# Rescheduling of the output-norm pieces, weight splits and filler matmuls around the HGRN2 input projection and the HGRN2 scan

A Trainium2 kernel in raw Bass, reviewed for correctness before it was run.

## The reference

~~~python
import jax, jax.numpy as jnp
from jax import lax
import numpy as np
D_MODEL = 1024
BATCH = 1
SEQ = 1024
DEPTH = 1
GDN_HEADS = 4
GDN_DK = 128
GDN_DV = 128
GDN_CONV = 4
GDN_CHUNK = 64
HG_HEADS = 4
HG_DF = 128
HG_DI = 128
HG_CHUNK = 16
N_BRANCH = 2
NORM_EPS = 1e-6
GDN_QK = GDN_HEADS * GDN_DK
GDN_V = GDN_HEADS * GDN_DV
HG_F = HG_HEADS * HG_DF
HG_I = HG_HEADS * HG_DI
SPLIT_SIZES = [2 * GDN_QK + GDN_V,
               GDN_HEADS,
               GDN_HEADS,
               GDN_V,
               HG_F,
               HG_F,
               HG_I,
               HG_I,
               N_BRANCH * D_MODEL]
IN_COLS = sum(SPLIT_SIZES)
SPLIT_IDX = [int(v) for v in np.cumsum(SPLIT_SIZES)[:-1]]
kernel_name = "hybrid_gdn_hgrn2_gated_merge"
def _rmsnorm(x, w):
    xf = x.astype(jnp.float32)
    y = xf * lax.rsqrt(jnp.mean(xf * xf, axis=-1, keepdims=True) + NORM_EPS)
    return (y * w.astype(jnp.float32)).astype(x.dtype)
def _l2norm(t):
    t = t.astype(jnp.float32)
    return t * lax.rsqrt(jnp.sum(t * t, axis=-1, keepdims=True) + NORM_EPS)
def _causal_depthwise_conv(x, w):
    k = w.shape[0]
    return lax.conv_general_dilated(
        x, w[:, None, :].astype(x.dtype), window_strides=(1,), padding=[(k - 1, 0)],
        dimension_numbers=("NWC", "WIO", "NWC"), feature_group_count=x.shape[-1])
def _masked_exp(diff, mask):
    return jnp.where(mask, jnp.exp(jnp.where(mask, diff, 0.0)), 0.0)
def _to_chunks(t, c):
    b, s, h = t.shape[:3]
    t = t.reshape((b, s // c, c, h) + t.shape[3:])
    return t.transpose((1, 0, 3, 2) + tuple(range(4, t.ndim)))
def _from_chunks(t):
    n, b, h, c = t.shape[:4]
    t = t.transpose((1, 0, 3, 2) + tuple(range(4, t.ndim)))
    return t.reshape((b, n * c, h) + t.shape[4:])
def _gated_delta_rule(q, k, v, g, beta):
    f32 = jnp.float32
    c = GDN_CHUNK
    dk, dv = q.shape[-1], v.shape[-1]
    q, k, v, g, beta = (_to_chunks(t.astype(f32), c) for t in (q, k, v, g, beta))
    G = jnp.cumsum(g, axis=-1)
    causal = jnp.tril(jnp.ones((c, c), bool))
    strict = jnp.tril(jnp.ones((c, c), bool), -1)
    L = _masked_exp(G[..., :, None] - G[..., None, :], causal)
    kb = k * beta[..., None]
    A = jnp.where(strict, jnp.einsum("nbhid,nbhjd->nbhij", kb, k) * L, 0.0)
    M = A + jnp.eye(c, dtype=f32)
    rhs = jnp.concatenate([v * beta[..., None], kb * jnp.exp(G)[..., None]], axis=-1)
    sol = lax.linalg.triangular_solve(M, rhs, left_side=True, lower=True, unit_diagonal=True)
    u, w = sol[..., :dv], sol[..., dv:]
    qs = q * (dk ** -0.5)
    a_qk = jnp.einsum("nbhid,nbhjd->nbhij", qs, k) * L
    qg = qs * jnp.exp(G)[..., None]
    kdec = k * jnp.exp(G[..., -1:] - G)[..., None]
    gl = jnp.exp(G[..., -1])
    def step(S, inp):
        u_c, w_c, qg_c, a_c, kd_c, gl_c = inp
        v_new = u_c - jnp.einsum("bhck,bhkv->bhcv", w_c, S)
        o = jnp.einsum("bhck,bhkv->bhcv", qg_c, S) + jnp.einsum("bhij,bhjv->bhiv", a_c, v_new)
        S = gl_c[..., None, None] * S + jnp.einsum("bhck,bhcv->bhkv", kd_c, v_new)
        return S, o
    S0 = jnp.zeros(q.shape[1:3] + (dk, dv), f32)
    _, o = lax.scan(step, S0, (u, w, qg, a_qk, kdec, gl))
    return _from_chunks(o)
def _hgrn2_chunked(q, k, v, log_f):
    f32 = jnp.float32
    c = HG_CHUNK
    q, k, v, log_f = (_to_chunks(t.astype(f32), c) for t in (q, k, v, log_f))
    G = jnp.cumsum(log_f, axis=-2)
    qg = q * jnp.exp(G)
    kdec = k * jnp.exp(G[..., -1:, :] - G)
    gl = jnp.exp(G[..., -1, :])
    causal = jnp.tril(jnp.ones((c, c), bool))[:, :, None]
    def step(S, inp):
        q_c, k_c, G_c, v_c, qg_c, kd_c, gl_c = inp
        D = _masked_exp(G_c[..., :, None, :] - G_c[..., None, :, :], causal)
        a = jnp.einsum("bhif,bhjf,bhijf->bhij", q_c, k_c, D)
        o = jnp.einsum("bhij,bhjv->bhiv", a, v_c) + jnp.einsum("bhcf,bhfv->bhcv", qg_c, S)
        S = gl_c[..., :, None] * S + jnp.einsum("bhcf,bhcv->bhfv", kd_c, v_c)
        return S, o
    S0 = jnp.zeros(q.shape[1:3] + (q.shape[-1], v.shape[-1]), f32)
    _, o = lax.scan(step, S0, (q, k, G, v, qg, kdec, gl))
    return _from_chunks(o)
def setup_inputs(seed: int = 0) -> dict:
    key = jax.random.key(seed)
    ks = jax.random.split(key, 12)
    f32 = jnp.float32
    x = jax.random.normal(ks[0], (BATCH, SEQ, D_MODEL), f32)
    norm_w = 1.0 + 0.02 * jax.random.normal(ks[1], (DEPTH, D_MODEL), f32)
    w_in = jax.random.normal(ks[2], (DEPTH, D_MODEL, IN_COLS), f32) * D_MODEL ** -0.5
    conv_w = jax.random.normal(ks[3], (DEPTH, GDN_CONV, 2 * GDN_QK + GDN_V), f32) * GDN_CONV ** -0.5
    a_log = jnp.log(jax.random.uniform(ks[4], (DEPTH, GDN_HEADS), f32, 1.0, 16.0))
    dt = jnp.exp(jax.random.uniform(ks[5], (DEPTH, GDN_HEADS), f32, np.log(1e-3), np.log(1e-1)))
    dt_bias = dt + jnp.log(-jnp.expm1(-dt))
    gdn_norm_w = 1.0 + 0.02 * jax.random.normal(ks[6], (DEPTH, GDN_DV), f32)
    hg_lb_logits = 0.1 * jax.random.normal(ks[7], (DEPTH, HG_F), f32)
    hg_norm_w = 1.0 + 0.02 * jax.random.normal(ks[8], (DEPTH, HG_DI), f32)
    w_branch = jax.random.normal(ks[9], (DEPTH, N_BRANCH, GDN_V, D_MODEL), f32) * GDN_V ** -0.5
    w_out = jax.random.normal(ks[10], (DEPTH, D_MODEL, D_MODEL), f32) * D_MODEL ** -0.5
    final_norm_w = 1.0 + 0.02 * jax.random.normal(ks[11], (D_MODEL,), f32)
    return {"x": x, "norm_w": norm_w, "w_in": w_in, "conv_w": conv_w, "a_log": a_log,
            "dt_bias": dt_bias, "gdn_norm_w": gdn_norm_w, "hg_lb_logits": hg_lb_logits,
            "hg_norm_w": hg_norm_w, "w_branch": w_branch, "w_out": w_out,
            "final_norm_w": final_norm_w}
def reference(x, norm_w, w_in, conv_w, a_log, dt_bias, gdn_norm_w, hg_lb_logits,
              hg_norm_w, w_branch, w_out, final_norm_w):
    f32 = jnp.float32
    b, s, _ = x.shape
    lb_p = jax.nn.softmax(hg_lb_logits.astype(f32), axis=0)
    lower_bounds = jnp.cumsum(lb_p, axis=0) - lb_p[0]
    h = x
    for l in range(DEPTH):
        xn = _rmsnorm(h, norm_w[l])
        proj = jnp.einsum("bsd,dc->bsc", xn, w_in[l])
        qkv, a_in, b_in, z_a, hq, hf, hi, z_b, gate = jnp.split(proj, SPLIT_IDX, axis=-1)
        qkv = jax.nn.silu(_causal_depthwise_conv(qkv, conv_w[l]))
        q, k, v = jnp.split(qkv, [GDN_QK, 2 * GDN_QK], axis=-1)
        q = _l2norm(q.reshape(b, s, GDN_HEADS, GDN_DK))
        k = _l2norm(k.reshape(b, s, GDN_HEADS, GDN_DK))
        v = v.reshape(b, s, GDN_HEADS, GDN_DV)
        g = -jnp.exp(a_log[l].astype(f32)) * jax.nn.softplus(a_in.astype(f32) + dt_bias[l].astype(f32))
        beta = jax.nn.sigmoid(b_in.astype(f32))
        o_a = _gated_delta_rule(q, k, v, g, beta)
        y_a = _rmsnorm(o_a, gdn_norm_w[l]) * jax.nn.silu(z_a.astype(f32).reshape(b, s, GDN_HEADS, GDN_DV))
        y_a = y_a.reshape(b, s, GDN_V).astype(x.dtype)
        lb = lower_bounds[l].reshape(HG_HEADS, HG_DF)
        f_logit = hf.astype(f32).reshape(b, s, HG_HEADS, HG_DF)
        f_gate = lb + (1.0 - lb) * jax.nn.sigmoid(f_logit)
        log_f = jnp.log(f_gate)
        k_h = (1.0 - lb) * jax.nn.sigmoid(-f_logit)
        o_b = _hgrn2_chunked(hq.reshape(b, s, HG_HEADS, HG_DF), k_h,
                             hi.reshape(b, s, HG_HEADS, HG_DI), log_f)
        y_b = _rmsnorm(o_b, hg_norm_w[l]) * jax.nn.silu(z_b.astype(f32).reshape(b, s, HG_HEADS, HG_DI))
        y_b = y_b.reshape(b, s, HG_I).astype(x.dtype)
        gate_a, gate_b = jnp.split(gate, 2, axis=-1)
        merged = (jax.nn.sigmoid(gate_a) * jnp.einsum("bsw,wd->bsd", y_a, w_branch[l, 0])
                  + jax.nn.sigmoid(gate_b) * jnp.einsum("bsw,wd->bsd", y_b, w_branch[l, 1]))
        h = h + jnp.einsum("bsd,de->bse", merged, w_out[l])
    return _rmsnorm(h, final_norm_w)
_drawn_inputs = setup_inputs
def setup_inputs(seed=0):
    import zlib
    import numpy as np
    out = dict(_drawn_inputs(seed))
    spreads = {}
    factors = {'norm_w': 3.095, 'gdn_norm_w': 8.0, 'hg_norm_w': 8.0, 'final_norm_w': 2.827}
    for name, (base, spread) in spreads.items():
        noise = np.random.default_rng([zlib.crc32(name.encode()), seed]).standard_normal(out[name].shape)
        drawn = base * np.exp(spread * noise) if base else spread * noise
        out[name] = __import__('jax').numpy.asarray(drawn.astype(out[name].dtype))
    for name, factor in factors.items():
        out[name] = (out[name] * factor).astype(out[name].dtype)
    return out
~~~

## The kernel before

This version passed the check below.

Parts that the change does not touch are left out, as marked.

~~~python
from contextlib import ExitStack
import concourse.bass as bass
from concourse import mybir
F32 = mybir.dt.float32
F32R = mybir.dt.float32r
I32 = mybir.dt.int32
ALU = mybir.AluOpType
ACT = mybir.ActivationFunctionType
P = 128
TOK = 1024
DM = 1024
NT = TOK // P
KS = DM // P
H = 4
HALF = 512
EPS = 1e-6
LV = 7
QSCALE = float(P) ** -0.5
MM = 3 * KS
S_AB, S_QKV, S_HQF, S_HI, S_ZA, S_ZB, S_MERGE = 0, 1, 13, 21, 25, 29, 33
S_OUT = S_MERGE + 3 * KS
NS = S_OUT + KS
RING = 3
# ... lines 24 to 30 left out
ALL_GROUPS = first_group(S_OUT)
def bass_hybrid_gdn_hgrn2(nc, xT, xtok, w_tiles, params, fnorm, consts, out):
    with ExitStack() as ctx:
# ... lines 34 to 44 left out
        def sem(name):
            return ctx.enter_context(nc.semaphore(name))
# ... lines 47 to 64 left out
        nw, cw = prm[:, 0:KS], prm[:, 8:56].rearrange("p (c j) -> p c j", j=4)
        gnw, hnw, lbl = prm[:, 56:57], prm[:, 57:58], prm[:, 58:62]
        alog, dtb = prm[0:H, 62:63], prm[0:H, 63:64]
        eps, one = col[:, 0:1], col[:, 1:2]
# ... lines 69 to 73 left out
        SLOT = 3 * HALF * 4
        X = place("X", [P, 9, 3 * HALF], F32, arena)
# ... lines 76 to 92 left out
        AT = sb("AT", [P, H, P])
        QK = sb("QK", [P, H, P])
# ... lines 95 to 98 left out
        T = sb("T", [P, H, P])
        TT = sb("TT", [P, H, P])
        X0 = sb("X0", [P, HALF])
        vnew = sb("vnew", [P, H, P])
        S = sb("S", [P, H, P])
        U = [sb(f"U{i}", [P, H, P]) for i in range(1, LV)]
# ... lines 105 to 108 left out
        hst = [sb(f"hst{i}", [P, HALF]) for i in range(2)]
        nrm = [sb(f"nrm{i}", [P, HALF]) for i in range(4)]
        sb = stack(w3b)
        HA = sb("HA", [P, H, P])
        kdt = sb("kdt", [P, H, P])
        HS = sb("HS", [P, H, P])
        TOT = sb("TOT", [P, H * P])
        KR1, FF1 = sb("KR1", [P, H, P]), sb("FF1", [P, H, P])
        assert w3b[0] >= w3[0]
        QP = [sb(f"QP{i}", [P, H, P]) for i in range(2)]
        KR = [sb("KR0", [P, H, P]), KR1]
        FF = [sb("FF0", [P, H, P]), FF1]
# ... lines 121 to 135 left out
        B = [ctx.enter_context(nc.psum_tensor(f"bank{i}", [P, HALF], F32)) for i in range(8)]
# ... lines 137 to 159 left out
        kd_ready = sem("kd_ready")
        ks_done, x0_done, tx_done, vn_done = sem("ks_done"), sem("x0_done"), sem("tx_done"), sem("vn_done")
        o_done, su_done, s_ready, oa_out = sem("o_done"), sem("su_done"), sem("s_ready"), sem("oa_out")
        hi_turned, hi_out = sem("hi_turned"), sem("hi_out")
        o_sq, o_ss, o_rs, o_nrm = sem("o_sq"), sem("o_ss"), sem("o_rs"), sem("o_nrm")
        hf_sig, hf_f, hk_lb, qf_done = sem("hf_sig"), sem("hf_f"), sem("hk_lb"), sem("qf_done")
        hd_psum, hl_psum, q_upd, k_upd = sem("hd_psum"), sem("hl_psum"), sem("q_upd"), sem("k_upd")
        hd_done, ha_done, tot_done = sem("hd_done"), sem("ha_done"), sem("tot_done")
        hk_turned, hk_out, ho_done, hs_done, hs_ready, ob_out = (
            sem("hk_turned"), sem("hk_out"), sem("ho_done"), sem("hs_done"), sem("hs_ready"), sem("ob_out"))
        z_sig, z_y = sem("z_sig"), sem("z_y")
        y_hi, y_lo = sem("y_hi"), sem("y_lo")
        g_sig, m_done = sem("g_sig"), sem("m_done")
        m_hi, m_lo = sem("m_hi"), sem("m_lo")
        out_done, h_res, h_rs, h_out = sem("out_done"), sem("h_res"), sem("h_rs"), sem("h_out")
        stored = sem("stored")
        def rows(t):
            return slice(P * t, P * (t + 1))
        def qkv(t):
            return X[:, t + 1, :].rearrange("p (c n) -> p c n", n=P)
        def blocks(ap, s):
            return ap.rearrange("p h (b e s) -> p (h b) e s", e=2, s=s)
        def packed(ap, s):
            return ap.rearrange("p (b s) -> p b s", s=s)
        def even_odd(ap, s):
            return ap.rearrange("p h (b e s) -> p h b e s", e=2, s=s)
        def mask(m, s):
            return m.rearrange("p (b s) -> p b s", s=s)[:, None, :, :].broadcast_to([P, 2, 64 // s, s])
        def pair(g):
            return slice(2 * g, 2 * g + 2)
        def by_head(ap):
            return ap[:, :, None].broadcast_to([P, H, P])
        def totals(lv, t, g=None):
            if lv == 0:
                tot = FF[t % 2][:].rearrange("p h n -> p (h n)")
            else:
                at = sum(H * P >> i for i in range(1, lv))
                tot = TOT[:, at:at + (H * P >> lv)]
            if g is not None:
                n = 2 * P >> lv
                tot = tot[:, n * g:n * (g + 1)]
            return tot.rearrange("p (b e) -> p b e", e=2)
        def level(t, lv, g):
            return (t * (LV - 1) + lv - 1) * 2 + g + 1
        def turned(t, lv, g):
            return (t * (LV - 2) + lv - 1) * 2 + g + 1
        def hlevel(t, lv, g):
            return (t * LV + lv) * 2 + g + 1
        def out_of_bank(eng, g):
            eng.wait_ge(acc_out[g % 2], g // 2 + 1)
        def leave(eng):
            eng.drain().then_inc(phase, 1)
        def enter(eng, n):
            eng.wait_ge(phase, 4 * n)
        def wout(k):
            if k < RING:
                i = (S_OUT + k) % RING
                return [w[i][:].rearrange("p k n -> p (k n)") for w in (whi, wlo)]
            return wohi[:, k, :], wolo[:, k, :]
        block = ctx.enter_context(nc.Block())
        @block.sync
        def _(sp):
            def load_w(s):
                if s >= 2:
                    sp.wait_ge(w_hi, s - 1)
                    sp.wait_ge(w_lo, s - 1)
                sp.dma_start(wraw[s % 2][:].rearrange("p k n -> p (k n)"), w_tiles[s]).then_inc(s_w[s % 2], 16)
            sp.dma_start(prm[:], params).then_inc(s_prm, 16)
            sp.dma_start(xraw[:, 0, :], xT[0:P, :]).then_inc(s_x[0], 16)
            load_w(0)
            for k in range(1, KS):
                sp.dma_start(xraw[:, k, :], xT[P * k:P * (k + 1), :]).then_inc(s_x[k], 16)
                if k == 4:
                    load_w(1)
            sp.dma_start(cst[:], consts).then_inc(s_cst, 16)
            for s in range(2, NS):
                load_w(s)
            sp.wait_ge(acc_done, ALL_GROUPS)
            sp.wait_ge(m_done, 2 * KS)
            for t in range(NT):
                sp.dma_start(hres[t][:], xtok[rows(t), :]).then_inc(s_res[t], 16)
            sp.wait_ge(m_hi, KS)
            sp.wait_ge(m_lo, KS)
            sp.dma_start(fnw[:], fnorm).then_inc(s_fn, 16)
            for t in range(NT):
                sp.wait_ge(h_out, t + 1)
                sp.dma_start(out[rows(t), :], hres[t][:]).then_inc(stored, 16)
            sp.wait_ge(stored, 16 * NT)
        @block.tensor
        def _(pe):
            def gemm(s, n0=0, n1=2 * MM):
                for n in range(n0, n1):
                    half, m = divmod(n, MM)
                    k, term = divmod(m, 3)
                    g = first_group(s) + half
                    if n == 0:
                        pe.wait_ge(w_hi, s + 1)
                        pe.wait_ge(w_lo, s + 1)
                    if m == 0 and s > S_QKV:
                        pe.wait_ge(acc_out[g % 2], g // 2)
                    w = wlo if term == 2 else whi
                    x = xlo if term == 1 else xhi
                    mm = nc.tensor.matmul(B[g % 2][:], w[s % RING][:, k, :], x[:, k, HALF * half:HALF * (half + 1)],
                                          start=(m == 0), stop=(m == MM - 1))
                    if m == MM - 1:
                        mm.then_inc(acc_done, 1)
            def square_sums(src, banks):
                for i, b in enumerate(banks):
                    mm = nc.tensor.matmul(B[b][:], ones[:], src[:, i, :], start=True, stop=True)
                return mm
# ... lines 270 to 291 left out
            for k in range(KS):
                pe.wait_ge(x_hi, k + 1)
                pe.wait_ge(x_lo, k + 1)
                for half in range(2):
# ... lines 296 to 301 left out
                    if k == KS - 1:
                        mm.then_inc(acc_done, 1)
            gemm(S_QKV, 0, 30)
            for half in range(2):
                pe.wait_ge(sq_added, KS - 1 + half)
                nc.tensor.matmul(B[2 + half][:], ones[:], sqa[:, HALF * half:HALF * (half + 1)],
                                 start=True, stop=True).then_inc(ss_done, 1)
            gemm(S_QKV, 30)
            for s in range(S_QKV + 1, S_HQF):
                for half in range(2):
                    gemm(s, MM * half, MM * (half + 1))
                    if s == S_QKV + 2 * H + 2 and half == 0:
                        norm_sums(0)
# ... lines 315 to 323 left out
            fed = [0] * NT
            def fill(t, n, upto=2 * MM):
                n = min(n, upto - fed[t])
                gemm(S_HQF + t, fed[t], fed[t] + n)
                fed[t] += n
            def new_values(t):
# ... lines 330 to 335 left out
            def outputs(t):
# ... lines 337 to 348 left out
                mm.then_inc(su_done, 1)
            fill(0, 12)
            for t in range(NT):
                last = t == NT - 1
                upto = 2 * MM - (14 if last else 0)
                if t:
                    new_values(t - 1)
# ... lines 356 to 367 left out
                mm.then_inc(kv_turned, 1)
                fill(t, 3)
                if t:
                    outputs(t - 1)
                fill(t, 6, upto)
                pe.wait_ge(tt_first, t + 1)
                pe.wait_ge(qk_ready, t + 1)
                for h in range(H):
                    mm = nc.tensor.transpose(B[6][:, P * h:P * (h + 1)], TT[:, h, :], ident)
                mm.then_inc(tt_turned, 1)
                fill(t, 3, upto)
                for lv in range(1, LV):
                    s = 1 << lv
                    for g in range(2):
# ... lines 382 to 390 left out
                        if lv > 1:
                            if lv == 2 and g == 0:
                                pe.wait_ge(s_ready, t + 1)
                            if lv == 3 and g == 0 and not last:
                                pe.wait_ge(gcs_out, t + 2)
                            if lv == 2 and g == 1 and not last:
                                pe.wait_ge(rs_done, 2 * t + 3)
                            for i in range(2):
                                mm = nc.tensor.transpose(B[3 + g][:, P * i:P * (i + 1)], T[:, 2 * g + i, :], ident)
                            mm.then_inc(tt_psum, 1)
                        fill(t, 1, upto)
                    for g in range(2):
                        pe.wait_ge(u_ready, level(t, lv, g))
                        if lv > 1:
                            pe.wait_ge(tt_ready, turned(t, lv - 1, g))
                        for i in range(2):
                            h = 2 * g + i
                            dst = packed(B[6 + g][:, 128 + 64 * i:128 + 64 * (i + 1)], s)
                            if lv < LV - 1:
                                mm = nc.tensor.matmul(dst, TT[:, h, :], blocks(U[lv - 1][:, h:h + 1, :], s)[:, :, 0, :],
                                                      start=True, stop=True)
                            else:
                                mm = nc.tensor.matmul(dst, U[lv - 1][:, h, :], blocks(TT[:, h:h + 1, :], s)[:, :, 1, :],
                                                      start=True, stop=True)
                        mm.then_inc(t_psum, 1)
                        fill(t, 2, upto)
                    if lv == 1 and not last:
                        norm_sums(t + 1)
                    if lv == 2 and not last:
                        decay_sums(t + 1)
                    if lv == 4:
                        pe.wait_ge(kg_done, 2 * (t + 1))
                        pe.wait_ge(s_ready, t + 1)
                        if last:
                            pe.wait_ge(kd_ready, t + 1)
                        else:
                            pe.wait_ge(rs_done, 2 * (t + 2))
                        for h in range(H):
                            mm = nc.tensor.matmul(B[2][:, P * h:P * (h + 1)], qkv(t)[:, H + h, :], S[:, h, :],
                                                  start=True, stop=True)
                        mm.then_inc(ks_done, 1)
                fill(t, 2 * MM, upto)
            fill(NT - 1, 2)
            new_values(NT - 1)
            fill(NT - 1, 6)
            outputs(NT - 1)
            fill(NT - 1, 2 * MM)
            leave(pe)
            def output_squares(n):
                pe.wait_ge(o_sq, n + 1)
                nc.tensor.matmul(B[4 + n % 4][:], ones[:], nrm[n % 4][:], start=True, stop=True).then_inc(o_ss, 1)
            for u in range(NT):
                gemm(S_HI + u // 2, MM * (u % 2), MM * (u % 2) + 20)
                output_squares(u)
                gemm(S_HI + u // 2, MM * (u % 2) + 20, MM * (u % 2) + 24)
                if u >= 1:
                    turn_hi = u - 1
                    out_of_bank(pe, 2 * S_HI + turn_hi)
                    if turn_hi:
                        pe.wait_ge(hi_out, turn_hi)
                    for i in range(4):
                        mm = nc.tensor.transpose(B[2][:, P * i:P * (i + 1)], hst[turn_hi % 2][:, P * i:P * (i + 1)],
                                                 ident)
                    mm.then_inc(hi_turned, 1)
            gemm(S_ZA, 0, 12)
            out_of_bank(pe, 2 * S_HI + NT - 1)
            pe.wait_ge(hi_out, NT - 1)
            for i in range(4):
                mm = nc.tensor.transpose(B[2][:, P * i:P * (i + 1)], hst[(NT - 1) % 2][:, P * i:P * (i + 1)], ident)
            mm.then_inc(hi_turned, 1)
            leave(pe)
            for t in range(NT):
                fed = [MM * (t % 2) + (12 if t == 0 else 0)]
                def fill(n):
                    n = min(n, MM * (t % 2 + 1) - fed[0])
                    gemm(S_ZA + t // 2, fed[0], fed[0] + n)
                    fed[0] += n
                KRt, QPt = KR[t % 2], QP[t % 2]
                pe.wait_ge(hk_lb, t + 1)
                if t:
                    pe.wait_ge(ob_out, t)
                else:
                    pe.wait_ge(hi_out, NT)
                for h in range(H):
                    mm = nc.tensor.matmul(B[6][:, P * h:P * (h + 1)], KRt[:, h, :], X[:, h, P * t:P * (t + 1)],
                                          start=True, stop=True)
                mm.then_inc(hd_psum, 1)
                fill(1)
                for lv in range(LV):
                    s = 1 << lv
                    for g in range(2):
                        if lv == 0:
                            pe.wait_ge(qf_done, t + 1)
                        else:
                            pe.wait_ge(q_upd, hlevel(t, lv - 1, g))
                            pe.wait_ge(k_upd, hlevel(t, lv - 1, g))
                        if lv >= 2:
                            pe.wait_ge(ha_done, hlevel(t, lv - 2, g))
                        for i in range(2):
                            h = 2 * g + i
                            mm = nc.tensor.matmul(packed(B[2 + 2 * g + lv % 2][:, 64 * i:64 * (i + 1)], s),
                                                  KRt[:, h, :], blocks(QPt[:, h:h + 1, :], s)[:, :, 1, :],
                                                  start=True, stop=True)
                        mm.then_inc(hl_psum, 1)
                        fill(1 + (lv % 2))
                pe.wait_ge(k_upd, hlevel(t, LV - 1, 1))
                pe.wait_ge(hs_ready, t + 1)
                for h in range(H):
                    mm = nc.tensor.transpose(B[7][:, P * h:P * (h + 1)], KRt[:, h, :], ident)
                mm.then_inc(hk_turned, 1)
                fill(1)
                pe.wait_ge(q_upd, hlevel(t, LV - 1, 1))
                pe.wait_ge(ha_done, hlevel(t, LV - 1, 1))
                for h in range(H):
                    nc.tensor.matmul(B[6][:, P * h:P * (h + 1)], HS[:, h, :], QPt[:, h, :], start=True, stop=False)
                    mm = nc.tensor.matmul(B[6][:, P * h:P * (h + 1)], hitok[:, t, h, :], HA[:, h, :],
                                          start=False, stop=True)
                mm.then_inc(ho_done, 1)
                pe.wait_ge(hk_out, t + 1)
                for h in range(H):
                    mm = nc.tensor.matmul(B[7][:, P * h:P * (h + 1)], kdt[:, h, :], hitok[:, t, h, :],
                                          start=True, stop=True)
                mm.then_inc(hs_done, 1)
                fill(24)
            leave(pe)
            for u in range(NT):
                if u < 2:
                    for i in range(4):
                        gemm(S_ZB, MM * u + (0, 10, 17, 21)[i], MM * u + (10, 17, 21, 24)[i])
                        output_squares(NT + 4 * u + i)
                else:
                    gemm(S_ZB + u // 2, MM * (u % 2), MM * (u % 2 + 1))
            leave(pe)
            for d in range(KS):
                gemm(S_MERGE + 3 * d)
                gemm(S_MERGE + 3 * d + 1)
                s = S_MERGE + 3 * d + 2
                pe.wait_ge(w_hi, s + 1)
                pe.wait_ge(w_lo, s + 1)
                if d == 0:
                    pe.wait_ge(y_hi, 2 * H)
                    pe.wait_ge(y_lo, 2 * H)
                for half in range(2):
                    part = slice(HALF * half, HALF * (half + 1))
                    for br in range(2):
                        g = first_group(s) + 2 * half + br
                        pe.wait_ge(acc_out[g % 2], g // 2)
                        for h in range(H):
                            for term in range(3):
                                w = wlo if term == 2 else whi
                                y = ylo if term == 1 else yhi
                                mm = nc.tensor.matmul(B[g % 2][:], w[s % RING][:, H * br + h, :], y[br][:, h, part],
                                                      start=(h == 0 and term == 0),
                                                      stop=(h == H - 1 and term == 2))
                        mm.then_inc(acc_done, 1)
# ... lines 546 to 580 left out
        def _(act):
            def link(ins, n=[0]):
                n[0] += 1
                ins.then_inc(astep, 1)
                act.wait_ge(astep, n[0])
            def split_hi(s):
                split_waits(act, s)
                nc.scalar.activation(split_target(s)[0], wraw[s % 2][:], ACT.Identity).then_inc(w_hi, 1)
# ... lines 589 to 595 left out
            for k in range(KS):
                act.wait_ge(s_x[k], 16)
                nc.scalar.activation(xhi[:, k, :], xraw[:, k, :], ACT.Identity, scale=nw[:, k:k + 1]).then_inc(x_hi, 1)
                if k == 0:
                    split_hi(0)
                elif k % 2 == 0:
                    square_x(k // 2 - 1)
            split_hi(1)
            for k in range(KS // 2 - 1, KS):
                square_x(k)
# ... lines 606 to 612 left out
            nc.scalar.activation(lbe, lbe, ACT.Exp).then_inc(ab_act, 1)
            split_hi(2)
            def squares(t):
                if t:
# ... lines 617 to 635 left out
            for u in range(2 * (S_HQF - S_QKV)):
# ... lines 637 to 644 left out
                if half:
                    split_hi(S_QKV + c + 2)
                if u == 4:
                    act.wait_ge(ab_row, 2)
# ... lines 649 to 669 left out
            for t in range(NT + 1):
# ... lines 671 to 673 left out
                if t:
                    act.wait_ge(o_done, t)
                    nc.scalar.activation(X[:, t - 1, 2 * HALF:3 * HALF], B[5][:], ACT.Identity).then_inc(oa_out, 1)
                if t < NT:
                    act.wait_ge(tt_turned, t + 1)
                    nc.scalar.activation(T[:].rearrange("p h n -> p (h n)"), B[6][:], ACT.Identity).then_inc(t_first, 1)
                if t < NT - 1:
                    squares(t + 1)
                for lv in range(1, LV - 1 if t < NT else 1):
                    if lv == 1 and t < NT - 1:
                        norm(t + 1, 1)
                    turned_t(t, lv)
                    if lv == 1 and t < NT - 1:
                        norm(t + 1, 0)
                    if lv == 3:
                        split_hi(S_HQF + t + 2)
                    if lv == 4 and t < NT - 1:
                        decays(t + 1)
            leave(act)
            enter(act, 2)
            def out_squares(n):
                if n >= 4:
                    act.wait_ge(o_nrm, n - 3)
                u = n - NT
                src = X[:, n, 2 * HALF:3 * HALF] if n < NT else X[:, u // 2, HALF * (u % 2):HALF * (u % 2 + 1)]
                nc.scalar.activation(nrm[n % 4][:], src, ACT.Square).then_inc(o_sq, 1)
            def out_rms(n):
                act.wait_ge(o_ss, n + 1)
                r = nrm[n % 4][:]
                link(nc.scalar.activation(r, B[4 + n % 4][:], ACT.Ln, bias=eps, scale=1.0 / P))
                nc.scalar.activation(r, r, ACT.Exp, scale=-0.5).then_inc(o_rs, 1)
            def hi_copy(u):
                act.wait_ge(hi_turned, u + 1)
                c, half = divmod(u, 2)
                nc.scalar.activation(hitok[:, 4 * half:4 * half + 4, c, :],
                                     B[2][:].rearrange("p (t n) -> p t n", n=P), ACT.Identity).then_inc(hi_out, 1)
            def forget(t):
                tile = X[:, 4:8, P * t:P * (t + 1)]
                if t >= 2:
                    act.wait_ge(hk_turned, t - 1)
                nc.scalar.activation(FF[t % 2][:], tile, ACT.Sigmoid).then_inc(hf_sig, 1)
                nc.scalar.activation(KR[t % 2][:], tile, ACT.Sigmoid, scale=-1.0).then_inc(hf_sig, 1)
                act.wait_ge(hf_sig, 2 * (t + 1))
                for h in range(H):
                    f = FF[t % 2][:, h, :]
                    ins = nc.scalar.activation(f, f, ACT.Identity, bias=lb[:, h:h + 1], scale=omlb[:, h:h + 1])
                ins.then_inc(hf_f, 1)
            for n in range(2):
                out_squares(n)
            for u in range(NT):
                out_rms(u)
                if u + 2 < NT:
                    out_squares(u + 2)
                if u % 2:
                    split_hi(S_HI + u // 2 + 2)
                if u:
                    hi_copy(u - 1)
            forget(0)
            hi_copy(NT - 1)
            leave(act)
            enter(act, 3)
            def z_gate(u):
                out_of_bank(act, 2 * S_ZA + u)
                nc.scalar.activation(sg[u % 2][:], zr[u % 2][:], ACT.Sigmoid).then_inc(z_sig, 1)
            for t in range(NT):
                if t < NT - 1:
                    forget(t + 1)
                if t:
                    z_gate(t - 1)
                if t % 2:
                    split_hi(S_ZA + t // 2 + 2)
                act.wait_ge(hk_turned, t + 1)
                nc.scalar.activation(kdt[:].rearrange("p h n -> p (h n)"), B[7][:], ACT.Identity).then_inc(hk_out, 1)
                act.wait_ge(ho_done, t + 1)
                nc.scalar.activation(X[:, 0:4, P * t:P * (t + 1)], B[6][:].rearrange("p (h n) -> p h n", n=P),
                                     ACT.Identity).then_inc(ob_out, 1)
            act.wait_ge(hs_ready, NT + 1)
            act.wait_ge(ob_out, NT)
            for n in range(2):
                out_squares(NT + n)
            z_gate(NT - 1)
            leave(act)
            enter(act, 4)
            nc.scalar.preload_act_table_set("natural_log_exp_and_others")
            for n in range(NT):
                out_rms(NT + n)
                if n + 2 < NT:
                    out_squares(NT + n + 2)
                if n % 4 == 3:
                    split_hi(S_ZB + n // 4 + 2)
            for u in range(NT):
                z_gate(NT + u)
                if u in (3, 5):
                    split_hi(S_ZB + u // 2 + 3)
            leave(act)
            enter(act, 5)
            for h in range(H):
                nc.scalar.activation(yhi[0][:, h, :].rearrange("p (t n) -> p t n", n=P),
                                     X[:, 0:NT, 2 * HALF + P * h:2 * HALF + P * (h + 1)], ACT.Identity).then_inc(y_hi, 1)
            act.wait_ge(y_lo, H)
            for h in range(H):
                nc.scalar.activation(yhi[1][:, h, :], X[:, h, 0:TOK], ACT.Identity).then_inc(y_hi, 1)
            for d in range(KS):
                for r in range(2):
                    for half in range(2):
                        out_of_bank(act, first_group(S_MERGE + 3 * d + r) + half)
                        buf = (gateb if r else merged[d])[:, HALF * half:HALF * (half + 1)]
                        nc.scalar.activation(buf, buf, ACT.Sigmoid).then_inc(g_sig, 1)
                    split_hi(S_MERGE + 3 * d + r + 2)
                if d < KS - 1:
                    split_hi(S_MERGE + 3 * d + 4)
            act.wait_ge(acc_done, first_group(S_OUT - 1))
            for k in range(KS):
                act.wait_ge(m_done, 2 * (k + 1))
                nc.scalar.activation(xhi[:, k, :], merged[k][:], ACT.Identity).then_inc(m_hi, 1)
                if k == 3:
                    split_hi(S_OUT + 1)
            for k in range(2, KS):
                split_hi(S_OUT + k)
            nc.scalar.preload_act_table_set("natural_log_exp_and_others")
            for t in range(NT):
# ... lines 795 to 799 left out
        def _(pool):
# ... lines 801 to 836 left out
            for u in range(NT):
                if u % 2:
                    split_lo(S_HI + u // 2 + 2)
            complement(0)
            leave(pool)
            enter(pool, 3)
            nc.gpsimd.memset(HS[:], 0.0).then_inc(hs_ready, 1)
            def z_apply(u):
# ... lines 845 to 854 left out
                if u >= NT:
                    pool.wait_ge(o_nrm, u + 1)
                nc.gpsimd.tensor_tensor(o, o, z3, ALU.mult).then_inc(z_y, 1)
            for t in range(NT):
# ... lines 859 to 889 left out
        def _(dve):
            V = nc.vector
# ... lines 892 to 1036 left out
                dve.wait_ge(kdc_done, t + 1)
                V.tensor_tensor(kdec[:], B[2][:].rearrange("p (h n) -> p h n", n=P), by_head(kdc),
                                ALU.mult).then_inc(kd_ready, 1)
                for lv in range(1, LV):
                    s = 1 << lv
                    if t == 0 and lv == 1:
                        dve.wait_ge(s_ready, 1)
                    for g in range(2):
                        dve.wait_ge(u_psum, level(t, lv, g))
                        V.tensor_tensor(even_odd(U[lv - 1][:, pair(g), :], s)[:, :, :, 0, :],
                                        B[6 + g][:, 0:128].rearrange("p (h b s) -> p h b s", h=2, s=s),
                                        mask(inv_mask[:, lv - 1, :], s), ALU.mult).then_inc(u_ready, 1)
                    for g in range(2):
                        dve.wait_ge(t_psum, level(t, lv, g))
                        if lv < LV - 1:
                            part = blocks(T[:, pair(g), :], s)[:, :, 0, :]
                        else:
                            part = blocks(TT[:, pair(g), :], s)[:, :, 1, :]
                        V.tensor_tensor(part, packed(B[6 + g][:, 128:256], s), part, ALU.add).then_inc(t_ready, 1)
                    if t < NT - 1:
                        if lv == 2:
                            differences(t + 1, (0, 1), False)
                        if lv == 3:
                            differences(t + 1, (2, 3), True)
                            norm_k(t + 1)
                        if lv == 4:
                            norm_q(t + 1)
                    if lv == 4:
                        take(2 * (S_HQF + t), X[:, t, 0:HALF])
                    if lv == 5:
                        dve.wait_ge(ks_done, t + 1)
                        dve.wait_ge(v_out, t + 1)
                        V.tensor_tensor(X0[:], vtok[:], B[2][:], ALU.subtract).then_inc(x0_done, 1)
                if t < NT - 1:
                    take(2 * (S_HQF + t) + 1, X[:, t, HALF:TOK])
            new_values(NT - 1)
            new_state(NT - 1)
            take(2 * (S_HQF + NT - 1) + 1, X[:, NT - 1, HALF:TOK])
            leave(dve)
            enter(dve, 2)
            def queries(t):
                if t >= 2:
                    dve.wait_ge(ho_done, t - 1)
                dve.wait_ge(hf_f, t + 1)
                V.tensor_tensor(QP[t % 2][:], X[:, 0:H, P * t:P * (t + 1)], FF[t % 2][:],
                                ALU.mult).then_inc(qf_done, 1)
            for u in range(NT):
                if u >= 2:
                    dve.wait_ge(hi_turned, u - 1)
                take(2 * S_HI + u, hst[u % 2][:])
                dve.wait_ge(o_rs, u + 1)
                o = X[:, u, 2 * HALF:3 * HALF]
                V.scalar_tensor_tensor(out=o, in0=o, scalar=gnw, in1=nrm[u % 4][:], op0=ALU.mult,
                                       op1=ALU.mult).then_inc(o_nrm, 1)
            queries(0)
            leave(dve)
            enter(dve, 3)
            def take_z(u):
                if u >= 2:
                    dve.wait_ge(z_y, u - 1)
                take(2 * S_ZA + u, zr[u % 2][:])
            def new_hstate(t, heads):
                dve.wait_ge(hs_done, t + 1)
                for h in heads:
                    ins = V.scalar_tensor_tensor(out=HS[:, h, :], in0=HS[:, h, :], scalar=TOT[:, 504 + h:505 + h],
                                                 in1=B[7][:, P * h:P * (h + 1)], op0=ALU.mult, op1=ALU.add)
                if H - 1 in heads:
                    ins.then_inc(hs_ready, 1)
            for t in range(NT):
                dve.wait_ge(hd_psum, t + 1)
                V.tensor_tensor(HA[:], B[6][:].rearrange("p (h n) -> p h n", n=P),
                                ident[:, None, :].broadcast_to([P, H, P]), ALU.mult).then_inc(hd_done, 1)
                for lv in range(LV):
                    s = 1 << lv
                    if lv:
                        dve.wait_ge(tot_done, LV * t + lv)
                    tot = totals(lv, t)
                    if lv == LV - 1:
                        dst = TOT[:, 504:508]
                    else:
                        dst = totals(lv + 1, t).rearrange("p b e -> p (b e)")
                    V.tensor_tensor(dst, tot[:, :, 0], tot[:, :, 1], ALU.mult).then_inc(tot_done, 1)
                    for g in range(2):
                        dve.wait_ge(hl_psum, hlevel(t, lv, g))
                        q_odd = blocks(QP[t % 2][:, pair(g), :], s)[:, :, 1, :]
                        V.tensor_tensor(q_odd, q_odd, totals(lv, t, g)[:, :, 0:1].broadcast_to([P, 128 // s, s]),
                                        ALU.mult).then_inc(q_upd, 1)
                    for g in range(2):
                        if lv:
                            dve.wait_ge(ha_done, hlevel(t, lv - 1, g))
                        else:
                            dve.wait_ge(hd_done, t + 1)
                        V.copy_predicated(even_odd(HA[:, pair(g), :], s)[:, :, :, 1, :],
                                          mask(hg_mask[:, lv, :].bitcast(I32), s),
                                          B[2 + 2 * g + lv % 2][:, 0:128].rearrange("p (h b s) -> p h b s", h=2, s=s)
                                          ).then_inc(ha_done, 1)
                    if lv in (1, 2) and t:
                        new_hstate(t - 1, range(2 * lv - 2, 2 * lv))
                    if lv == 4 and t < NT - 1:
                        queries(t + 1)
                    if lv == 5 and t:
                        take_z(t - 1)
            new_hstate(NT - 1, range(H))
            take_z(NT - 1)
            leave(dve)
            enter(dve, 4)
            for u in range(NT):
                take_z(NT + u)
                for n in range(4 * u, min(4 * u + 4, NT)):
                    dve.wait_ge(o_rs, NT + n + 1)
                    o = X[:, n // 2, HALF * (n % 2):HALF * (n % 2 + 1)]
                    V.scalar_tensor_tensor(out=o, in0=o, scalar=hnw, in1=nrm[n % 4][:], op0=ALU.mult,
                                           op1=ALU.mult).then_inc(o_nrm, 1)
            leave(dve)
            enter(dve, 5)
# ... lines 1152 to 1198 left out
            for e in range(2):
                for i, t in enumerate(range(NT) if e else (*range(2, NT), 0, 1)):
                    if e == 0:
                        dve.wait_ge(s_res[t], 16)
# ... lines 1203 to 1225 left out
def kernel(**inputs):
# ... lines 1227 to 1257 left out
    aps = [nc.dram_tensor(n, v.shape, mybir.dt.from_np(v.dtype), kind="ExternalInput").ap()
           for n, v in arrays.items()]
    out = nc.dram_tensor("out", (TOK, DM), F32, kind="ExternalOutput").ap()
# ... lines 1261 to 1264 left out
~~~

## The change

The eight output-norm pieces of the delta-rule branch are packed into the first six trips of the HGRN2 value projection, following a shared table `pieces_beside` that the tensor, scalar and vector engines all read. The last two trips are then free, so the last weight split of the phase and `forget(0)` can run earlier on the scalar engine. In the HGRN2 scan, the filler matmuls are spread so that each trip's 24 projection matmuls are issued before the final transposes.

~~~diff
--- before.py
+++ after.py
@@ -206,8 +206,9 @@
         def hlevel(t, lv, g):
             return (t * LV + lv) * 2 + g + 1
         def out_of_bank(eng, g):
             eng.wait_ge(acc_out[g % 2], g // 2 + 1)
+        pieces_beside = ((0,), (1, 2), (3,), (4, 5), (6,), (7,), (), ())
         def leave(eng):
             eng.drain().then_inc(phase, 1)
         def enter(eng, n):
             eng.wait_ge(phase, 4 * n)
@@ -439,11 +440,13 @@
             def output_squares(n):
                 pe.wait_ge(o_sq, n + 1)
                 nc.tensor.matmul(B[4 + n % 4][:], ones[:], nrm[n % 4][:], start=True, stop=True).then_inc(o_ss, 1)
             for u in range(NT):
-                gemm(S_HI + u // 2, MM * (u % 2), MM * (u % 2) + 20)
-                output_squares(u)
-                gemm(S_HI + u // 2, MM * (u % 2) + 20, MM * (u % 2) + 24)
+                for i, n in enumerate(pieces_beside[u]):
+                    gemm(S_HI + u // 2, MM * (u % 2) + 18 * i, MM * (u % 2) + 18 + 6 * i)
+                    output_squares(n)
+                done = (0, 18, 24)[len(pieces_beside[u])]
+                gemm(S_HI + u // 2, MM * (u % 2) + done, MM * (u % 2) + 24)
                 if u >= 1:
                     turn_hi = u - 1
                     out_of_bank(pe, 2 * S_HI + turn_hi)
                     if turn_hi:
@@ -491,9 +494,10 @@
                             mm = nc.tensor.matmul(packed(B[2 + 2 * g + lv % 2][:, 64 * i:64 * (i + 1)], s),
                                                   KRt[:, h, :], blocks(QPt[:, h:h + 1, :], s)[:, :, 1, :],
                                                   start=True, stop=True)
                         mm.then_inc(hl_psum, 1)
-                        fill(1 + (lv % 2))
+                        fill(1 if lv in (2, 4, 6) else 2)
+                fill(2)
                 pe.wait_ge(k_upd, hlevel(t, LV - 1, 1))
                 pe.wait_ge(hs_ready, t + 1)
                 for h in range(H):
                     mm = nc.tensor.transpose(B[7][:, P * h:P * (h + 1)], KRt[:, h, :], ident)
@@ -720,16 +724,18 @@
                 ins.then_inc(hf_f, 1)
             for n in range(2):
                 out_squares(n)
             for u in range(NT):
-                out_rms(u)
-                if u + 2 < NT:
-                    out_squares(u + 2)
-                if u % 2:
-                    split_hi(S_HI + u // 2 + 2)
+                for n in pieces_beside[u]:
+                    out_rms(n)
+                    if n + 2 < NT:
+                        out_squares(n + 2)
+                if u in (1, 3, 5, 6):
+                    split_hi(S_HI + (u + 1) // 2 + 1)
+                if u == NT - 1:
+                    forget(0)
                 if u:
                     hi_copy(u - 1)
-            forget(0)
             hi_copy(NT - 1)
             leave(act)
             enter(act, 3)
             def z_gate(u):
@@ -1083,12 +1089,13 @@
             for u in range(NT):
                 if u >= 2:
                     dve.wait_ge(hi_turned, u - 1)
                 take(2 * S_HI + u, hst[u % 2][:])
-                dve.wait_ge(o_rs, u + 1)
-                o = X[:, u, 2 * HALF:3 * HALF]
-                V.scalar_tensor_tensor(out=o, in0=o, scalar=gnw, in1=nrm[u % 4][:], op0=ALU.mult,
-                                       op1=ALU.mult).then_inc(o_nrm, 1)
+                for n in pieces_beside[u]:
+                    dve.wait_ge(o_rs, n + 1)
+                    o = X[:, n, 2 * HALF:3 * HALF]
+                    V.scalar_tensor_tensor(out=o, in0=o, scalar=gnw, in1=nrm[n % 4][:], op0=ALU.mult,
+                                           op1=ALU.mult).then_inc(o_nrm, 1)
             queries(0)
             leave(dve)
             enter(dve, 3)
             def take_z(u):
~~~

## The check

The check is the build for the chip, then a run in the instruction-level simulator with its race detector on. The run must end, and the outputs must be finite and agree with the reference within bounds. The ways it can end:

A. it passes
B. a data race: two accesses to the same memory (SBUF, PSUM or DRAM) that nothing orders, a PSUM bank conflict among them
C. a semaphore race: a wait that different increments can meet, or an increment or clear that is not ordered with a wait and can change what the wait sees
D. deadlock or hang: instructions wait on each other for ever, whether the build finds the cycle, the simulator stops, or the run times out
E. NaN or inf turns up in an output or on the way
F. wrong values: finite, but they differ from the reference by more than the check allows
G. a read of memory that was never written or still holds another tile's data, or an access out of bounds
H. the build refuses the kernel: no space, an operand or instruction that the hardware rules do not allow, or a check of the builder such as low-precision accumulation
I. the chip stops the program with an error

## The review, before the run

**Matmul pieces on the tensor engine.** With one piece in a trip, the slices are 0–18, the square sum, then 18–24. With two they are 0–18, 18–24, and an empty tail because `done` is 24. With none it is 0–24. Each group still gets 24 matmuls and one `acc_done`. Safe.

**o_sq, o_ss, o_rs, o_nrm.** All three engines walk n = 0..7 in the same order.
- `out_squares(4)` on trip 1 needs `o_nrm` ≥ 1, which the vector engine gives on its trip 0.
- `out_squares(6)` and `out_squares(7)` on trip 3 need 3 and 4, given on vector trips 1 and 2.
- `output_squares(2)` on trip 1 needs `o_sq` ≥ 3, issued after `out_rms(0)`.
- There is no cycle.

**Banks 4–7 and nrm[n % 4].** Piece n reuses what piece n−4 used. `out_squares(n)` follows `out_rms(n-4)` on the same engine and waits on `o_nrm`, and the matmul waits on `o_sq`. Safe.

**hst and hi_turned/hi_out.** The waits and counts are unchanged. `hi_copy(u - 1)` still runs once per trip from u = 1, plus the last one. Safe.

**forget(0) earlier.** It reads `X[:, 4:8, 0:128]` and writes `FF[0]` and `KR[0]`. The norm pieces touch only columns 1024 and up of X. Safe.

**Scan filler.** The fills are 1 + 2·(2+2+1+2+1+2+1) = 23, and `fill(2)` is capped at 24. On t = 0 only 12 remain. Bank reuse still waits on `acc_out`. Safe.

**Weight splits: the least trusted place.** The old code split `S_HI + u // 2 + 2` at u = 1, 3, 5, 7, which is tiles 23, 24, 25, 26. The new code runs `if u in (1, 3, 5, 6): split_hi(S_HI + (u + 1) // 2 + 1)`. The offsets are 2, 3, 4 and then (6+1)//2+1 = 4, so the tiles are 23, 24, 25, 25. Tile 25 is split twice and tile 26 (`S_ZA + 1`) never. Phase 3 resumes at `S_ZA + 0 + 2` = 27, so nothing repairs it.

The count on `w_hi` still comes out right, so nothing blocks. The ordering does not hold:
- The first split of 25 brings `w_hi` to 26. `load_w(27)` waits for `w_hi` ≥ 26 and `w_lo` ≥ 26, then writes `wraw[27 % 2]` = `wraw[1]`.
- The second split of 25 reads `wraw[25 % 2]`, the same buffer, and no wait holds the DMA behind it. Its own DMA wait inside `split_waits` (body left out) should already be met.
- The second split also rewrites `whi[25 % 3]` = `whi[1]`. The low-half split on GpSimd (body left out) presumably subtracts that buffer from the raw tile once `w_hi` is 26, so it would be reading while the scalar engine writes.

The windows are close. Between the two splits the scalar engine runs only `hi_copy(4)`. A 1024-element activation takes about 1 µs and a two-input GpSimd pass about 2.2 µs, by the rates in the Trainium skill's "ScalarE: Activation LUTs" and "GPSIMD Engine Reference". Even without overlap, no semaphore orders the pairs.

The tensor engine's read of `whi[1]` in `gemm(S_ZA, 0, 12)` is ordered. Trip 7 waits for `hi_out` ≥ 6, and `hi_copy(5)` follows the second split on the in-order scalar engine.

If the race were not reported, `gemm(S_ZA + 1)` would pass its `w_hi` ≥ 27 wait on the duplicate increment. It would then multiply with `whi[26 % 3]` = `whi[2]`, which still holds tile 23. Two heads of `z_a` would be wrong and the output finite. That is the later failure; the detector should stop the run earlier, on `wraw[1]` or `whi[1]`.

**Deadlock.** The totals of `w_hi` and `w_lo` are unchanged, so every wait is met. **Semaphore race.** `w_hi` is raised only by the scalar engine, in order. **Uninitialised reads.** `whi[2]` was written for tile 23. **Build.** No new shapes or operands.

Chances: A 2%, B 84%, C 2%, D 2%, E 1%, F 7%, G 1%, H 1%, I 0%.

Forecast: B

## The result

The version failed with a data race.

~~~text
RaceCondition: Single-core race (core 0)
WRITE(whi1_52) without proper synchronization with prior op WRITE(whi1_52) which is Activation instruction #295, but this WRITE is only synchronized with Activation instructions through #293.
Prior Instruction I-6553 : ACT Activation wait:S[acc_done]>=46 out=[dt.float32r@whi1_52_set:[[1024, 128], [1, 1024]]] in=[dt.float32@wraw1_58_set:[[1024, 128], [1, 1024]], 0, 1, 0] func=ActivationFunctionType.Identity  update:S[w_hi]++1
Current Instruction I-6558 : ACT Activation wait:S[acc_done]>=46 out=[dt.float32r@whi1_52_set:[[1024, 128], [1, 1024]]] in=[dt.float32@wraw1_58_set:[[1024, 128], [1, 1024]], 0, 1, 0] func=ActivationFunctionType.Identity  update:S[w_hi]++1
~~~

## The repair

A later version passed the same check. Against the failing version:

~~~diff
--- before.py
+++ after.py
@@ -724,19 +724,19 @@
                 ins.then_inc(hf_f, 1)
             for n in range(2):
                 out_squares(n)
             for u in range(NT):
                 for n in pieces_beside[u]:
                     out_rms(n)
                     if n + 2 < NT:
                         out_squares(n + 2)
                 if u in (1, 3, 5, 6):
-                    split_hi(S_HI + (u + 1) // 2 + 1)
+                    split_hi(S_HI + (u + 4) // 2)
                 if u == NT - 1:
                     forget(0)
                 if u:
                     hi_copy(u - 1)
             hi_copy(NT - 1)
             leave(act)
             enter(act, 3)
             def z_gate(u):
                 out_of_bank(act, 2 * S_ZA + u)
~~~

## Why

The fault is one line of the new scalar-engine loop: `split_hi(S_HI + (u + 1) // 2 + 1)`, guarded by `if u in (1, 3, 5, 6):`. With `S_HI` = 21, trips 1, 3, 5 and 6 give tiles 23, 24, 25 and 25. The version before gave 23, 24, 25 and 26 with `S_HI + u // 2 + 2`. The new rounding agrees with the old one on odd trips only, and the last split had just moved from trip 7 to the even trip 6.

So tile 25 is split twice and tile 26 is never split into its high part. Both activations read `wraw[25 % 2]` = `wraw[1]` and write `whi[25 % 3]` = `whi[1]`. These are the `wraw1_58` and `whi1_52` of the message. Both also carry `wait:S[acc_done]>=46`. With two accumulation groups per tile, 46 is the end of tile 22, the previous occupant of `whi[1]`.

Normally the same slot is written again three tiles later. That split waits on a higher `acc_done` count, which can only come from matmuls that waited for the earlier split. Here the second write waits for the same 46 as the first, so its wait says nothing about the first write having finished.

The printed numbers fit a count of the loop. On trip 5, `pieces_beside[5]` is `(7,)`. `out_rms(7)` issues an Ln under `link`, then an Exp, and the split of tile 25 follows. If that split is #295, the Exp is #294 and the linked Ln is #293. The `astep` wait in `link` is the last thing that makes the scalar engine wait for its own work, hence "through #293". `hi_copy(4)` comes next; its `hi_turned` wait adds no knowledge of #295. Trip 6 has no norm pieces and goes straight to the second split, which the detector rejects. The match to #293 is a count from the code; the tool does not name that instruction.

The repair changes only the tile expression, to `split_hi(S_HI + (u + 4) // 2)`. Trips 1, 3, 5 and 6 now give 23, 24, 25 and 26. The last split reads `wraw[0]` and writes `whi[2]`, so the repeated write of `whi[1]` disappears and tile 26 gets its high part. The expression equals the old `u // 2 + 2`. This is a cure: the wrong tile was the cause and the race was its first visible sign. Moving the last split to trip 6 stays, and that version passed.

The table `pieces_beside`, the regrouped norm pieces on three engines, the extra `fill(2)` and the earlier `forget(0)` are unchanged by the repair, and that version passed, so none of them is a fault in itself. The table's empty trip 6 does leave no `link` between the two splits.

The evidence does not settle whether the detector would also have objected to the load of tile 27 into `wraw[1]`, or to GpSimd's use of `whi[1]`, because the run stopped at the first report. How far the outputs would have been off is also not run. The GpSimd loop still does `split_lo(S_HI + u // 2 + 2)` and so handles tile 26. If its left-out body subtracts the buffer `whi[2]` from the raw tile, the low part would make up for much of the stale high part.

## On a chip

Yes in one respect, by the code: `whi[2]` would still hold tile 23 when the matmuls of tile 26 use it, on every run and whatever the timing; the size of the output error depends on the left-out `split_lo`, so it is not settled. The reported pair itself would write equal values if `wraw[1]` had not yet been reloaded, so in that case it would probably do no harm by itself; no wait in the printed code holds the reload with tile 27 behind the second read. No chip run is shown.

## The review in hindsight

The deciding step was right: evaluating the new expression at every trip, "the tiles are 23, 24, 25, 25", and seeing that the `w_hi` count still comes out, so that nothing blocks. It also named `whi[1]` among the likely places.

The pair it expected was not the one reported. It listed the DMA against the second read, and GpSimd against the second write. It left out the two scalar-engine writes themselves, although both target `whi[25 % 3]` behind the same tile's waits with no `link` between them.

The sentence "Two heads of `z_a` would be wrong" has two flaws. A tile holds 128 output columns, in `KS` slices, and `S_ZA` to `S_ZB` spans four tiles for four heads, so tile 26 is one head. And under the review's own presumption that GpSimd subtracts `whi` from the raw tile, the low part of tile 26 would partly compensate. The visible line `split_lo(S_HI + u // 2 + 2)` shows that GpSimd still processes tile 26, so the later wrong values were less certain than stated.

## What to carry to other kernels

When a periodic action moves to another trip, evaluate its index at every trip in the guard and compare the list with the old one and with the partner engine's loop. An expression that agrees on odd trips can repeat a value on an even one. A count semaphore does not notice that one item was done twice and another never. Off the tensor engine, two writes to one buffer by the same engine still need a wait or an explicit drain that implies the first has finished; in this run the detector did not accept program order for that.
